# Expert-overflow bookkeeping and the residual/down-bias setup moved into the first expert's gate/up pass, with new PSUM scratch banks

A Trainium2 kernel in raw Bass, reviewed for correctness before it was run.

## The reference

~~~python
import jax, jax.numpy as jnp
from jax import lax
import numpy as np
D_MODEL = 1024
BATCH = 1
SEQ = 256
DEPTH = 1
N_MEM = 256
MEM_HEADS = 4
MEM_HEAD_DIM = 128
MEM_WIDTH = MEM_HEADS * MEM_HEAD_DIM
GDN_HEADS = 4
GDN_HEAD_DIM = 128
GDN_WIDTH = GDN_HEADS * GDN_HEAD_DIM
GDN_CONV = 4
GDN_CHUNK = 64
CONV_WIDTH = 512
SHORT_CONV = 3
N_BRANCH = 3
N_EXPERTS = 32
TOP_K = 4
D_FF_EXPERT = 1024
SWIGLU_LIMIT = 7.0
SWIGLU_ALPHA = 1.702
MOE_BLOCK = 256
LN_EPS = 1e-5
RMS_EPS = 1e-6
DEEPNORM_ALPHA = (2 * DEPTH) ** 0.25
DEEPNORM_BETA = (8 * DEPTH) ** -0.25
IN_SPLIT_SIZES = (3 * GDN_WIDTH, GDN_HEADS, GDN_HEADS, GDN_WIDTH,
                  CONV_WIDTH, CONV_WIDTH, CONV_WIDTH, MEM_WIDTH, N_BRANCH * D_MODEL)
D_IN_PROJ = 3 * GDN_WIDTH + 2 * GDN_HEADS + GDN_WIDTH + 3 * CONV_WIDTH + MEM_WIDTH + N_BRANCH * D_MODEL
kernel_name = 'hybrid_gdn_shortconv_memxattn_moe_deepnorm'
def layer_norm(x, g, b):
    xf = x.astype(jnp.float32)
    mu = jnp.mean(xf, axis=-1, keepdims=True)
    var = jnp.mean(jnp.square(xf - mu), axis=-1, keepdims=True)
    y = (xf - mu) * lax.rsqrt(var + LN_EPS) * g.astype(jnp.float32) + b.astype(jnp.float32)
    return y.astype(x.dtype)
def l2_normalize(x):
    return x * lax.rsqrt(jnp.sum(jnp.square(x), axis=-1, keepdims=True) + RMS_EPS)
def causal_depthwise_conv(x, w):
    k_w = w.shape[0]
    return lax.conv_general_dilated(
        x, w[:, None, :].astype(x.dtype), window_strides=(1,), padding=[(k_w - 1, 0)],
        dimension_numbers=('NWC', 'WIO', 'NWC'), feature_group_count=x.shape[-1])
def gated_delta_rule_chunked(q, k, v, g, beta):
    b_, h_, t_, dk = q.shape
    dv = v.shape[-1]
    nc = t_ // GDN_CHUNK
    def chunks(t):
        return t.reshape(b_, h_, nc, GDN_CHUNK, *t.shape[3:])
    q, k, v, g, beta = chunks(q), chunks(k), chunks(v), chunks(g), chunks(beta)
    g_cum = jnp.cumsum(g, axis=-1)
    pos = jnp.arange(GDN_CHUNK)
    causal = pos[:, None] >= pos[None, :]
    strict = pos[:, None] > pos[None, :]
    decay = jnp.exp(jnp.where(causal, g_cum[..., :, None] - g_cum[..., None, :], -jnp.inf))
    k_beta = k * beta[..., None]
    kk = jnp.where(strict, jnp.einsum('bhnid,bhnjd->bhnij', k_beta, k) * decay, 0.0)
    rhs = jnp.concatenate([v * beta[..., None], k_beta * jnp.exp(g_cum)[..., None]], axis=-1)
    sol = lax.linalg.triangular_solve(kk + jnp.eye(GDN_CHUNK, dtype=kk.dtype), rhs,
                                      left_side=True, lower=True, unit_diagonal=True)
    u, k_cum = sol[..., :dv], sol[..., dv:]
    qk = jnp.einsum('bhnid,bhnjd->bhnij', q, k) * decay
    q_dec = q * jnp.exp(g_cum)[..., None]
    k_end = k * jnp.exp(g_cum[..., -1:] - g_cum)[..., None]
    chunk_dec = jnp.exp(g_cum[..., -1])
    def step(state, inp):
        u_c, kc_c, qk_c, qd_c, ke_c, cd_c = inp
        v_new = u_c - jnp.einsum('bhcd,bhde->bhce', kc_c, state)
        o_c = jnp.einsum('bhcd,bhde->bhce', qd_c, state) + jnp.einsum('bhij,bhje->bhie', qk_c, v_new)
        state = state * cd_c[..., None, None] + jnp.einsum('bhcd,bhce->bhde', ke_c, v_new)
        return state, o_c
    xs = tuple(jnp.moveaxis(t, 2, 0) for t in (u, k_cum, qk, q_dec, k_end, chunk_dec))
    s0 = jnp.zeros((b_, h_, dk, dv), jnp.float32)
    _, o = lax.scan(step, s0, xs)
    return jnp.moveaxis(o, 0, 2).reshape(b_, h_, t_, dv)
def token_mixer(x, mem, w_in, conv_qkv, conv_mix, a_log, dt_bias, gdn_norm, w_mem_kv, w_br, w_o):
    b_, t_, _ = x.shape
    f32 = jnp.float32
    split_idx = np.cumsum(IN_SPLIT_SIZES)[:-1].tolist()
    proj = x @ w_in
    qkv, a, bt, z, xc, gb, gc, qm, gl = jnp.split(proj, split_idx, axis=-1)
    qkv = jax.nn.silu(causal_depthwise_conv(qkv, conv_qkv)).astype(f32)
    q, k, v = jnp.split(qkv, 3, axis=-1)
    def heads(t):
        return t.reshape(b_, t_, GDN_HEADS, GDN_HEAD_DIM).transpose(0, 2, 1, 3)
    q = l2_normalize(heads(q)) * (GDN_HEAD_DIM ** -0.5)
    k = l2_normalize(heads(k))
    v = heads(v)
    g = -(jnp.exp(a_log.astype(f32)) * jax.nn.softplus(a.astype(f32) + dt_bias.astype(f32)))
    g = g.transpose(0, 2, 1)
    beta = jax.nn.sigmoid(bt.astype(f32)).transpose(0, 2, 1)
    o = gated_delta_rule_chunked(q, k, v, g, beta).transpose(0, 2, 1, 3)
    o = o * lax.rsqrt(jnp.mean(jnp.square(o), axis=-1, keepdims=True) + RMS_EPS) * gdn_norm.astype(f32)
    zz = z.reshape(b_, t_, GDN_HEADS, GDN_HEAD_DIM).astype(f32)
    y_a = (o * jax.nn.silu(zz)).reshape(b_, t_, GDN_WIDTH).astype(x.dtype)
    y_b = gb * causal_depthwise_conv(gc * xc, conv_mix)
    kv = mem @ w_mem_kv
    km, vm = jnp.split(kv, 2, axis=-1)
    qh = qm.reshape(b_, t_, MEM_HEADS, MEM_HEAD_DIM)
    km = km.reshape(b_, -1, MEM_HEADS, MEM_HEAD_DIM)
    vm = vm.reshape(b_, -1, MEM_HEADS, MEM_HEAD_DIM)
    s = jnp.einsum('bthd,bmhd->bhtm', qh, km).astype(f32) * (MEM_HEAD_DIM ** -0.5)
    p = jax.nn.softmax(s, axis=-1).astype(x.dtype)
    y_m = jnp.einsum('bhtm,bmhd->bthd', p, vm).reshape(b_, t_, MEM_WIDTH)
    gates = jax.nn.sigmoid(gl.reshape(b_, t_, N_BRANCH, D_MODEL))
    merged = (gates[:, :, 0] * (y_a @ w_br[0])
              + gates[:, :, 1] * (y_b @ w_br[1])
              + gates[:, :, 2] * (y_m @ w_br[2]))
    return merged @ w_o
def moe_ffn(x, w_router, b_router, w_gate_up, b_gate_up, w_down, b_down):
    b_, t_, d_ = x.shape
    n_tok = b_ * t_
    xt = x.reshape(n_tok, d_)
    logits = (xt @ w_router + b_router).astype(jnp.float32)
    top_logits, top_idx = lax.top_k(logits, TOP_K)
    top_w = jax.nn.softmax(top_logits, axis=-1).astype(x.dtype)
    n_assign = n_tok * TOP_K
    flat_e = top_idx.reshape(n_assign)
    flat_tok = jnp.arange(n_assign, dtype=jnp.int32) // TOP_K
    flat_w = top_w.reshape(n_assign)
    order = jnp.argsort(flat_e)
    sorted_e = flat_e[order]
    counts = jnp.bincount(flat_e, length=N_EXPERTS)
    padded = (counts + MOE_BLOCK - 1) // MOE_BLOCK * MOE_BLOCK
    pad_end = jnp.cumsum(padded)
    pad_start = pad_end - padded
    start = jnp.cumsum(counts) - counts
    dest = pad_start[sorted_e] + jnp.arange(n_assign, dtype=jnp.int32) - start[sorted_e]
    n_blocks = (n_assign + N_EXPERTS * (MOE_BLOCK - 1) + MOE_BLOCK - 1) // MOE_BLOCK
    n_slots = n_blocks * MOE_BLOCK
    slot_tok = jnp.zeros((n_slots,), jnp.int32).at[dest].set(flat_tok[order])
    slot_w = jnp.zeros((n_slots,), x.dtype).at[dest].set(flat_w[order])
    block_e = jnp.minimum(jnp.searchsorted(pad_end, jnp.arange(n_blocks) * MOE_BLOCK, side='right'),
                          N_EXPERTS - 1)
    def expert_block(args):
        tok, wgt, e = args
        xb = xt[tok]
        gu = xb @ w_gate_up[e] + b_gate_up[e]
        gate, up = jnp.split(gu, 2, axis=-1)
        gate = jnp.minimum(gate, SWIGLU_LIMIT)
        up = jnp.clip(up, -SWIGLU_LIMIT, SWIGLU_LIMIT)
        h = (up + 1.0) * (gate * jax.nn.sigmoid(gate * SWIGLU_ALPHA))
        return (h @ w_down[e] + b_down[e]) * wgt[:, None]
    ys = lax.map(expert_block, (slot_tok.reshape(n_blocks, MOE_BLOCK),
                                slot_w.reshape(n_blocks, MOE_BLOCK), block_e))
    out = jax.ops.segment_sum(ys.reshape(n_slots, d_), slot_tok, num_segments=n_tok)
    return out.reshape(b_, t_, d_)
def setup_inputs(seed: int = 0) -> dict:
    key = jax.random.key(seed)
    ks = jax.random.split(key, 24)
    f32 = jnp.float32
    L = DEPTH
    def nrm(k, shape, scale):
        return jax.random.normal(k, shape, f32) * scale
    dt = jnp.exp(jax.random.uniform(ks[7], (L, GDN_HEADS), f32, float(np.log(1e-3)), float(np.log(1e-1))))
    return {
        'x': nrm(ks[0], (BATCH, SEQ, D_MODEL), 1.0),
        'mem': nrm(ks[1], (BATCH, N_MEM, D_MODEL), 1.0),
        'ln0_g': 1.0 + nrm(ks[2], (D_MODEL,), 0.02),
        'ln0_b': nrm(ks[3], (D_MODEL,), 0.02),
        'w_in': nrm(ks[4], (L, D_MODEL, D_IN_PROJ), D_MODEL ** -0.5),
        'conv_qkv': nrm(ks[5], (L, GDN_CONV, 3 * GDN_WIDTH), GDN_CONV ** -0.5),
        'conv_mix': nrm(ks[6], (L, SHORT_CONV, CONV_WIDTH), SHORT_CONV ** -0.5),
        'a_log': jnp.log(jax.random.uniform(ks[8], (L, GDN_HEADS), f32, 1.0, 16.0)),
        'dt_bias': dt + jnp.log(-jnp.expm1(-dt)),
        'gdn_norm': 1.0 + nrm(ks[9], (L, GDN_HEAD_DIM), 0.02),
        'w_mem_kv': nrm(ks[10], (L, D_MODEL, 2 * MEM_WIDTH), D_MODEL ** -0.5),
        'w_br': nrm(ks[11], (L, N_BRANCH, GDN_WIDTH, D_MODEL), GDN_WIDTH ** -0.5),
        'w_o': nrm(ks[12], (L, D_MODEL, D_MODEL), DEEPNORM_BETA * D_MODEL ** -0.5),
        'ln1_g': 1.0 + nrm(ks[13], (L, D_MODEL), 0.02),
        'ln1_b': nrm(ks[14], (L, D_MODEL), 0.02),
        'w_router': nrm(ks[15], (L, D_MODEL, N_EXPERTS), D_MODEL ** -0.5),
        'b_router': nrm(ks[16], (L, N_EXPERTS), 0.01),
        'w_gate_up': nrm(ks[17], (L, N_EXPERTS, D_MODEL, 2 * D_FF_EXPERT), D_MODEL ** -0.5),
        'b_gate_up': nrm(ks[18], (L, N_EXPERTS, 2 * D_FF_EXPERT), 0.01),
        'w_down': nrm(ks[19], (L, N_EXPERTS, D_FF_EXPERT, D_MODEL), DEEPNORM_BETA * D_FF_EXPERT ** -0.5),
        'b_down': nrm(ks[20], (L, N_EXPERTS, D_MODEL), 0.01),
        'ln2_g': 1.0 + nrm(ks[21], (L, D_MODEL), 0.02),
        'ln2_b': nrm(ks[22], (L, D_MODEL), 0.02),
    }
def reference(x, mem, ln0_g, ln0_b, w_in, conv_qkv, conv_mix, a_log, dt_bias, gdn_norm,
              w_mem_kv, w_br, w_o, ln1_g, ln1_b, w_router, b_router, w_gate_up, b_gate_up,
              w_down, b_down, ln2_g, ln2_b):
    h = layer_norm(x, ln0_g, ln0_b)
    for l in range(DEPTH):
        mix = token_mixer(h, mem, w_in[l], conv_qkv[l], conv_mix[l], a_log[l], dt_bias[l],
                          gdn_norm[l], w_mem_kv[l], w_br[l], w_o[l])
        h = layer_norm(DEEPNORM_ALPHA * h + mix, ln1_g[l], ln1_b[l])
        ffn = moe_ffn(h, w_router[l], b_router[l], w_gate_up[l], b_gate_up[l], w_down[l], b_down[l])
        h = layer_norm(DEEPNORM_ALPHA * h + ffn, ln2_g[l], ln2_b[l])
    return h
_drawn_inputs = setup_inputs
def setup_inputs(seed=0):
    import zlib
    import numpy as np
    out = dict(_drawn_inputs(seed))
    spreads = {}
    factors = {'gdn_norm': 4.293,
     'b_router': 2.933,
     'b_gate_up': 8.0,
     'b_down': 8.0,
     'ln2_g': 2.751,
     'ln2_b': 2.828}
    for name, (base, spread) in spreads.items():
        noise = np.random.default_rng([zlib.crc32(name.encode()), seed]).standard_normal(out[name].shape)
        drawn = base * np.exp(spread * noise) if base else spread * noise
        out[name] = __import__('jax').numpy.asarray(drawn.astype(out[name].dtype))
    for name, factor in factors.items():
        out[name] = (out[name] * factor).astype(out[name].dtype)
    return out
~~~

## The kernel before

This version passed the check below.

Parts that the change does not touch are left out, as marked.

~~~python
from contextlib import ExitStack
import concourse.bass as bass
from concourse import mybir
F32 = mybir.dt.float32
F32R = mybir.dt.float32r
I32 = mybir.dt.int32
U32 = mybir.dt.uint32
BF16 = mybir.dt.bfloat16
ALU = mybir.AluOpType
ACT = mybir.ActivationFunctionType
AX = mybir.AxisListType
P = 128
D = 1024
T = 256
NT = T // P
KD = D // P
H = 4
DH = 128
W = H * DH
NMEM = 256
CHUNK = 64
NPB = NT * H
LEVELS = 6
NE = 32
TOPK = 4
FF = 1024
CAP = 64
EXTRA = T * TOPK // CAP
ITEMS = NE + EXTRA + 1
SLOT = 4096
RAW = 3
PIECE = SLOT // 4
SPLITS = 3
EC = 6
RING = 10
ROUND = 5
ROUNDS = (NE - 2) // ROUND
assert ROUND * EC % RING == 0 and ROUNDS * ROUND == NE - 2
LN_EPS = 1e-5
RMS_EPS = 1e-6
ALPHA = 2 ** 0.25
LIMIT = 7.0
SWIGLU_ALPHA = 1.702
NOT_HERE = 1000.0
BIG = 1e30
C_QKV, C_AB = 0, 3 * W
C_Z = C_AB + 2 * H
C_XC, C_GB, C_GC, C_QM = C_Z + W, C_Z + 2 * W, C_Z + 3 * W, C_Z + 4 * W
C_GL = C_Z + 5 * W
MIXER_SLOTS = (
# ... lines 51 to 56 left out
N_MIX = len(MIXER_SLOTS)
GDN_STEPS = (
# ... lines 59 to 120 left out
SCHEDULE, PIECES_OF = mixer_schedule()
NOT_UNITS = ("g", "prep", "ln", "ya", "sum hi", "sum", "soft", "log decay")
UNITS = [s for s in SCHEDULE if s[0] not in NOT_UNITS]
BANKS = 3
def hybrid_layer(nc, x, mem, ln0_g, ln0_b, w_in, conv_qkv, conv_mix, a_log, dt_bias, gdn_norm,
                 w_mem_kv, w_br, w_o, ln1_g, ln1_b, w_router, b_router, w_gate_up, b_gate_up,
                 w_down, b_down, ln2_g, ln2_b, out):
    with ExitStack() as ctx:
        def sb(name, shape, dt=F32, scope=ctx):
            return scope.enter_context(nc.sbuf_tensor(name, shape, dt))
        def sem(name):
            return ctx.enter_context(nc.semaphore(name))
        ROW_MIX = 4 * 3 * H
        ROW_NORM = ROW_MIX + 3 * H
        ROW_G = ROW_NORM + 1
        ROW_B, N_ROWS = ROW_G + KD, ROW_G + 2 * KD
        ps = [ctx.enter_context(nc.psum_tensor(f"bank{n}", [P, 512], F32)) for n in range(8)]
# ... lines 138 to 188 left out
        EARLY = 22000
        e = Space(sb("early", [P, EARLY], scope=early), EARLY)
        R = 1024
# ... lines 192 to 201 left out
        LT = e.new(NPB, P)
# ... lines 203 to 212 left out
        DEAD = e.used
# ... lines 214 to 219 left out
        GATED = e.used
# ... lines 221 to 225 left out
        LATE = 36670
        l = Space(sb("late", [P, LATE]), LATE)
        first_slots = [l.new(SLOT) for _ in range(3)]
        bgu, bdown = l.new(FF), l.new(D)
        lnp1 = l.new(2, D)
        assert l.used <= DEAD
# ... lines 232 to 234 left out
        h_tok = gate1
        slot_iota, part_iota, e_iota = l.new(P), l.new(P), l.new(NE)
        e_row = l.new(CAP)
        onehot, onehot_w = l.new(NT, CAP), l.new(NT, P)
        ranks, weights, ids = l.new(NT, ITEMS), l.new(NT, ITEMS), l.new(ITEMS)
        logits, el, mask = l.new(NT, NE), l.new(NT, NE), l.new(NT, NE)
        top_v, top_f, top_e = l.new(NT, 8), l.new(NT, 8), l.new(NT, 8)
        r_neg, r_sum, r_rec = l.new(NT), l.new(NT), l.new(NT)
        q16, sel, selb = l.new(EXTRA), l.new(EXTRA), l.new(EXTRA)
        cnt, ext, ext2 = l.new(1), l.new(1), l.new(1)
        assert l.used <= GATED, (l.used, GATED)
        hidT = lnp1[:, 0, 0:512].rearrange("p (a b) -> p a b", b=P)
        y_tok = lnp1[:, 0, 512:1024]
        scatter = lnp1[:, 1, 0:T]
        weightT = lnp1[:, 1, T:2 * T]
        sig1 = lnp1[:, 1, 512:1024]
        rankT = sig1[:, 0:T]
        late_slots = [l.new(SLOT) for _ in range(4)]
        x1T = l.at(l.used - KD * T, KD, T)
        X_COLS = [slice(2 * P * (b // 2) + b % 2, 2 * P * (b // 2 + 1), 2) for b in range(4)]
        RING_SLOTS = [raw[:, n, :] for n in range(RAW)] + first_slots + late_slots
# ... lines 256 to 264 left out
        piece_in = [sem(f"piece_in{n}") for n in range(4)]
        raw_in = [sem(f"raw_in{n}") for n in range(RAW)]
        first_in = [sem(f"first_in{n}") for n in range(3)]
        late_in = [sem(f"late_in{n}") for n in range(4)]
        split_hi = sem("split_hi")
        split_lo = {"dve": sem("split_lo_dve"), "pool": sem("split_lo_pool")}
        joint_piece = sem("joint_piece")
        bank_full = [sem(f"bank_full{n}") for n in range(BANKS)]
        bank_free = [sem(f"bank_free{n}") for n in range(BANKS)]
        bank_hi = sem("bank_hi")
        x1_ready = sem("x1_ready")
        consts, pads = sem("consts"), sem("pads")
        cols_turned, cols_ready = sem("cols_turned"), sem("cols_ready")
        pool_chain, dve_chain, act_chain = sem("pool_chain"), sem("dve_chain"), sem("act_chain")
        ln_var, ln_root, ln_done = sem("ln_var"), sem("ln_root"), sem("ln_done")
        conv_done, silu_done = sem("conv_done"), sem("silu_done")
        g_pe, g_dve, g_act, g_pool = sem("g_pe"), sem("g_dve"), sem("g_act"), sem("g_pool")
        ab_split, ab_act, ab_dve = sem("ab_split"), sem("ab_act"), sem("ab_dve")
        g_dve_scal, g_dve_sq = sem("g_dve_scal"), sem("g_dve_sq")
        att_max, att_p = sem("att_max"), sem("att_p")
        gate_used = sem("gate_used")
        yb_ready, yb_hi, yb_split = sem("yb_ready"), sem("yb_hi"), sem("yb_split")
        ya_ready, ya_hi, ya_split = sem("ya_ready"), sem("ya_hi"), sem("ya_split")
        sum_ready, sum_hi, sum_split = sem("sum_ready"), sem("sum_hi"), sem("sum_split")
        r_max, r_exp, r_mask, r_sel, r_cols, r_items = (sem(n) for n in (
            "r_max", "r_exp", "r_mask", "r_sel", "r_cols", "r_items"))
        moe_consts = sem("moe_consts")
        onehots, gathered, tokens_in = sem("onehots"), sem("gathered"), sem("tokens_in")
        rows_copied, x_turned = sem("rows_copied"), sem("x_turned")
        chunks_used = sem("chunks_used")
        gu_done, gate_cut, sig_done, hid_done = sem("gu_done"), sem("gate_cut"), sem("sig_done"), sem("hid_done")
        gate_done, gate_sig, up_cut = sem("gate_done"), sem("gate_sig"), sem("up_cut")
        hid_turned, hid_copied = sem("hid_turned"), sem("hid_copied")
        down_done, y_copied = sem("down_done"), sem("y_copied")
        sc_turned, sc_copied, half_done = sem("sc_turned"), sem("sc_copied"), sem("half_done")
        half_out, out_stored = sem("half_out"), sem("out_stored")
        unit_at = {u: n for n, u in enumerate(UNITS)}
        def bank_of(u):
            return unit_at[u] % BANKS
        def turn_of(u):
            return unit_at[u] // BANKS + 1
        piece_end, joint = {}, 0
        for u in UNITS:
            for q in PIECES_OF.get(u, []):
                if len(PIECES_OF[u]) == 4 and q < PIECES_OF[u][3]:
                    joint += 1
                    piece_end[q] = (joint_piece, joint)
                else:
                    v = u[:-1] + (1,) if u[0] in ("vm", "wo") else u
                    piece_end[q] = (bank_full[bank_of(v)], turn_of(v))
        LO_ENGINE = ["dve" if q < 2 else "pool" if q % 2 == 0 or MIXER_SLOTS[q // 4][0] == "br" else "dve" for q in range(4 * N_MIX)]
        def lo_engine(q):
            return LO_ENGINE[q]
        def lo_count(q, who=None):
            return LO_ENGINE[:q + 1].count(who or LO_ENGINE[q])
        def piece_views(q):
# ... lines 321 to 332 left out
        GP, GD, GA = {}, {}, {}
# ... lines 334 to 342 left out
        def act_gdn(act, name):
# ... lines 344 to 355 left out
            elif name == "tokens":
# ... lines 357 to 361 left out
                ins.then_inc(g_act, 1)
            elif name.startswith("lx") and name != "lx0":
                act.wait_ge(g_pe, GP[name])
                for n in range(2):
# ... lines 366 to 485 left out
        def dve_gdn(v, name, step):
# ... lines 487 to 490 left out
            if name == "scalars":
                v.wait_ge(g_pe, GP[name])
                step(d.tensor_copy(gcum, ps[3][:, 0:NPB].rearrange("p (t h) -> p t h", t=NT)))
                d.tensor_tensor(kend_s, ps[3][:, NPB:2 * NPB].rearrange("p (t h) -> p t h", t=NT), gcum,
                                ALU.subtract).then_inc(g_dve, 1)
            elif name == "decay":
                v.wait_ge(g_pe, GP[name])
# ... lines 498 to 583 left out
            elif name == "olen":
                v.wait_ge(g_act, GA["state3"])
                of = o_tok.rearrange("p t (h n) -> p (t h) n", h=H)
                step(d.tensor_tensor(LT, of, of, ALU.mult))
                d.tensor_reduce(o_ss, LT, AX.X, ALU.add).then_inc(g_dve, 1)
                v.wait_ge(g_act, GA[name])
                step(d.reciprocal(o_rs, o_rs))
# ... lines 591 to 605 left out
        def prep_lo(eng, ops, q, who):
            if lo_engine(q) == who:
                src, hi, lo = piece_views(q)
                eng.wait_ge(split_hi, q + 1)
                ops.tensor_tensor(lo, src, as_f32(hi), ALU.subtract).then_inc(split_lo[who], 1)
        def slot_dma(sp, n):
            kind, c = MIXER_SLOTS[n]
# ... lines 613 to 635 left out
        RING_IN = raw_in + first_in + late_in
        MIXER_FILLS = [len(range(r or RAW, N_MIX, RAW)) if r < RAW else 0 for r in range(RING)]
# ... lines 638 to 653 left out
        EARLY_CHUNKS = {15: 3, 16: 4, 17: 5}
        block = ctx.enter_context(nc.Block())
        @block.sync
        def _(sp):
# ... lines 658 to 683 left out
            for r in range(2):
                sp.dma_start(bgu[NE * r:NE * (r + 1), :], b_gate_up[0, :, FF * r:FF * (r + 1)]).then_inc(ebias_in, 16)
            sp.dma_start(bdown[0:NE, :], b_down[0]).then_inc(ebias_in, 16)
            bcast(lnp1[:, 0, :], ln1_g.broadcast_to([P, D]), lnp_in[1])
            bcast(lnp1[:, 1, :], ln1_b.broadcast_to([P, D]), lnp_in[1])
# ... lines 689 to 709 left out
            bcast(lnp2[:, 1, :], ln2_b.broadcast_to([P, D]), lnp_in[2])
            sp.wait_ge(r_items, 1)
            n_items = sp.value_load(count_i[0:1, 0:1], min_val=NE, max_val=NE + EXTRA)
            with sp.If_ne(sp.to_reg(n_items), NE):
# ... lines 714 to 727 left out
        def _(pool):
# ... lines 729 to 764 left out
            MASK_LEVEL = {("g", "tokens"): 0}
# ... lines 766 to 788 left out
            eng.memset(weights, 0.0)
            eng.memset(ids, 0.0).then_inc(moe_consts, 1)
            pool.wait_ge(lnp_in[1], 32)
            for t in range(NT):
                pool.wait_ge(bank_full[bank_of(("x1T", t, 1))], turn_of(("x1T", t, 1)))
                step(eng.tensor_tensor(hx[:, t, :], hx[:, t, :], lnp1[:, 0, :], ALU.mult))
                eng.tensor_tensor(hx[:, t, :], hx[:, t, :], lnp1[:, 1, :], ALU.add).then_inc(x1_ready, 1)
        @block.scalar
        def _(act):
# ... lines 798 to 813 left out
            for s in SCHEDULE:
# ... lines 815 to 906 left out
                elif kind == "logits":
                    t = s[1]
                    act.wait_ge(r_max, t + 1)
                    a.activation(el[:, t, :], logits[:, t, :], ACT.Exp, bias=r_neg[:, t:t + 1])
                    a.activation(top_e[:, t, 0:TOPK], top_v[:, t, 0:TOPK], ACT.Exp,
                                 bias=r_neg[:, t:t + 1], accum_out=r_sum[:, t:t + 1]).then_inc(r_exp, 1)
                elif kind == "g":
                    act_gdn(act, s[1])
# ... lines 915 to 926 left out
            item(0)
            act.wait_ge(r_items, 1)
            n_items = act.value_load(count_i[0:1, 0:1], min_val=NE, max_val=NE + EXTRA)
            with act.Fori(1, n_items) as i:
# ... lines 931 to 934 left out
        def _(pe):
# ... lines 936 to 945 left out
            def project(s, rhs_hi, rhs_lo, c=0, nk=KD):
# ... lines 947 to 950 left out
                ins.then_inc(bank_full[bank_of(s)], 1)
            def project_rows(s, lhs_hi, lhs_lo, sums=False):
                both = [s, s[:-1] + (1,)]
                for j, q in enumerate(PIECES_OF[s]):
# ... lines 955 to 966 left out
                    if j < 3:
                        ins.then_inc(joint_piece, 1)
            def residual(t):
                for c in range(2):
                    mm(ps[4 + 2 * t + c][:, :], alpha_ident[:], hx[:, t, c * 512:(c + 1) * 512],
# ... lines 972 to 976 left out
            for s in SCHEDULE:
# ... lines 978 to 1009 left out
                elif kind == "ab":
                    pe.wait_ge(rows_in, 80)
                    tr(ps[3][:, 0:N_ROWS], small_rows[:, :], ident[0:N_ROWS, 0:N_ROWS]).then_inc(cols_turned, 1)
                    wait_copied(pe, "hT", 4)
                    pe.wait_ge(ab_split, 2)
# ... lines 1015 to 1031 left out
                elif kind == "pT":
                    pe.wait_ge(att_p, s[1] + 1)
                    for m in range(2):
                        for t in range(NT):
                            ins = tr(bk[:, m * T + t * P:m * T + (t + 1) * P], probs[:, s[1], t, m * P:(m + 1) * P], ident[:])
                    ins.then_inc(bank_full[b], 1)
                elif kind == "ym":
# ... lines 1039 to 1063 left out
                elif kind == "rank":
                    pe.wait_ge(x1_ready, 1)
                    residual(0)
                    pe.wait_ge(r_mask, 1)
                    mm(bk[:, 0:NE], before[:], mask[:, 0, :], start=True, stop=True)
                    mm(bk[:, NE:2 * NE], ones[:], mask[:, 0, :], start=True, stop=False)
                    mm(bk[:, NE:2 * NE], before[:], mask[:, 1, :], start=False, stop=True)
                    for t in range(NT):
                        ins = mm(bk[0:NE, 2 * NE:2 * NE + 1], mask[:, t, :], ones[:, 0:1], start=(t == 0), stop=(t == 1))
                    ins.then_inc(bank_full[b], 1)
            def gather():
# ... lines 1075 to 1079 left out
            def turn_tokens(i):
                pe.wait_ge(rows_copied, i + 1)
                for b in range(4):
                    ins = tr(ps[0][:, b * P:(b + 1) * P], x_tok[:, X_COLS[b]], ident[:])
                ins.then_inc(x_turned, 1)
            def bias():
                for c in range(2):
                    for n in range(2):
                        rows = slice(NE * n, NE * (n + 1))
                        mm(ps[1 + n][64 * c:64 * c + 64, :], e_row[rows, :], bgu[rows, 512 * c:512 * (c + 1)],
                           start=True, stop=False)
            def gate_up(i, places, first=False):
                pe.wait_ge(tokens_in, i + 1)
                bias()
                for q in range(4):
                    slot, landed, count = places[q]
                    pe.wait_ge(landed, count)
                    w = slot.rearrange("p (k n) -> p k n", k=2)
                    for at, bk in ((0, ps[1]), (FF, ps[2])):
                        for kk in range(2):
                            k = 2 * q + kk
                            for c in range(2):
                                ins = mm(bk[64 * c:64 * c + 64, :], x_slotT[:, k % 4, 64 * (k // 4):64 * (k // 4) + 64],
                                         w[:, kk, at + 512 * c:at + 512 * (c + 1)], start=False, stop=(k == KD - 1))
                        if q == 3 and at == 0:
                            ins.then_inc(gate_done, 1)
                    ins.then_inc(chunks_used if q < 3 else gu_done, 1)
                    if q == 0 and not first:
                        turn_scatter(i - 1)
                    if q == 1:
                        pe.wait_ge(onehots, i + 2)
                        gather()
            def turn_hidden(i):
                pe.wait_ge(hid_done, i + 1)
                for c in range(4):
                    ins = tr(ps[3][:, c * P:(c + 1) * P], h_tok[:, c:4 * P:4], ident[:])
                ins.then_inc(hid_turned, 1)
            def down(i, places):
                pe.wait_ge(hid_copied, i + 1)
                for q in range(2):
                    slot, landed, count = places[4 + q]
                    pe.wait_ge(landed, count)
                    w = slot.rearrange("p (k n) -> p k n", k=4)
                    for kk in range(4):
                        for c in range(2):
                            ins = mm(ps[3][64 * c:64 * c + 64, :], hidT[:, kk, 64 * q:64 * q + 64],
                                     w[:, kk, c * 512:(c + 1) * 512], start=(q == 0 and kk == 0),
                                     stop=(q == 1 and kk == 3))
                    ins.then_inc(chunks_used if q < 1 else down_done, 1)
            def turn_scatter(i):
                pe.wait_ge(y_copied, 2 * i + 2)
                for t in range(NT):
                    ins = tr(ps[3][:, t * P:(t + 1) * P], onehot_w[:, t, :], ident[:])
                ins.then_inc(sc_turned, 1)
            def scatter_tile(t, done=None):
                for c in range(2):
                    ins = mm(ps[4 + 2 * t + c][:, :], scatter[64 * c:64 * c + 64, t * P:(t + 1) * P],
                             y_tok[64 * c:64 * c + 64, :], start=False, stop=True, skip_group_check=True)
                    if done is not None:
                        ins.then_inc(done, 1)
            def scatter_add(i):
                pe.wait_ge(sc_copied, i + 1)
                for t in range(NT):
                    scatter_tile(t)
            pe.wait_ge(bank_free[bank_of(("rank", 0))], turn_of(("rank", 0)))
            keep_warm(6)
            pe.wait_ge(onehots, 1)
            pe.wait_ge(x1_ready, 2)
            pe.wait_ge(ebias_in, 48)
            gather()
            turn_tokens(0)
            gate_up(0, item_places(0), first=True)
            for t in range(NT):
                tr(ps[7][0:NE, t * P:(t + 1) * P], ranks[:, t, 0:NE], ident[:])
            for t in range(NT):
                ins = tr(ps[7][0:NE, T + t * P:T + (t + 1) * P], weights[:, t, 0:NE], ident[:])
            ins.then_inc(r_cols, 1)
            turn_hidden(0)
            turn_tokens(1)
            mm(ps[6][0:NE, 0:1], before[0:NE, 0:NE], ext[0:NE, :], start=True, stop=True)
            mm(ps[6][:, 1:2], ones[0:NE, :], ext[0:NE, :], start=True, stop=True).then_inc(r_cols, 1)
            down(0, item_places(0))
            pe.wait_ge(r_sel, 1)
            for t in range(NT):
                o = ps[6][:, t * EXTRA:(t + 1) * EXTRA]
                mm(o, rankT[0:NE, t * P:(t + 1) * P], sel[0:NE, :], start=True, stop=False)
                mm(o, ones[0:NE, :], selb[0:NE, :], start=False, stop=True)
            for t in range(NT):
                mm(ps[6][:, (2 + t) * EXTRA:(3 + t) * EXTRA], weightT[0:NE, t * P:(t + 1) * P], sel[0:NE, :],
                   start=True, stop=True)
            mm(ps[6][:, 4 * EXTRA:5 * EXTRA], part_iota[0:NE, :], sel[0:NE, :], start=True,
               stop=True).then_inc(r_cols, 1)
            pe.wait_ge(r_items, 1)
            residual(1)
            for t in range(NT):
                for c in range(2):
                    mm(ps[4 + 2 * t + c][:, :], weightT[0:NE, t * P:(t + 1) * P], bdown[0:NE, 512 * c:512 * (c + 1)],
                       start=False, stop=True, skip_group_check=True)
            n_items = pe.value_load(count_i[0:1, 0:1], min_val=NE, max_val=NE + EXTRA)
            def item(i, places):
                gate_up(i, places)
                scatter_add(i - 1)
                turn_hidden(i)
                turn_tokens(i + 1)
                down(i, places)
            with pe.Fori(0, ROUNDS) as j:
                for u in range(ROUND):
                    item(ROUND * j + (1 + u), item_places(1 + u, j))
            with pe.Fori(NE - 1, n_items) as i:
                item(i, further_places(i))
            pe.wait_ge(tokens_in, n_items + 1)
            for t in range(NT):
                ins = tr(ps[0][:, t * P:(t + 1) * P], onehot_w[:, t, :], ident[:])
            ins.then_inc(sc_turned, 1)
            pe.wait_ge(sc_copied, n_items)
            pe.wait_ge(y_copied, 2 * n_items)
            for t in range(NT):
                scatter_tile(t, half_done)
        @block.vector
        def _(v):
            d = nc.vector
            chain = [0]
# ... lines 1202 to 1205 left out
            def half_stats(t, c):
                return d.bn_stats(ln_stats[t][c], hx[:, t, 512 * c:512 * c + 512])
            def normalise(n, t, params=None):
                xt = hx[:, t, :]
                both = tiny.at(12 * t, 12)
# ... lines 1211 to 1213 left out
                v.wait_ge(ln_var, NT * n + t + 1)
                if params is None:
                    ins = d.tensor_scalar(xt, xt, ln_mv[:, t, 0:1], ln_rstd[:, t:t + 1], ALU.subtract, ALU.mult)
                else:
                    step(d.scalar_tensor_tensor(out=xt, in0=xt, scalar=ln_mv[:, t, 0:1], in1=params[:, 0, :],
                                                op0=ALU.subtract, op1=ALU.mult))
                    ins = d.scalar_tensor_tensor(out=xt, in0=xt, scalar=ln_rstd[:, t:t + 1], in1=params[:, 1, :],
                                                 op0=ALU.mult, op1=ALU.add)
                ins.then_inc(ln_done, 1)
                v.wait_ge(ln_done, NT * n + t + 1)
            hi_parts = 0
            for s in SCHEDULE:
# ... lines 1226 to 1232 left out
                if kind == "ln":
                    n, t = s[1:]
                    if n == 0:
# ... lines 1236 to 1241 left out
                        if t == 1:
                            v.wait_ge(ab_in, 16)
                            step(d.tensor_copy(w_ab_hi[:], w_ab))
                            d.tensor_tensor(w_ab_lo[:], w_ab, as_f32(w_ab_hi[:]), ALU.subtract).then_inc(ab_split, 2)
                    else:
                        normalise(1, t)
                    continue
                if kind == "ya":
                    v.wait_ge(ya_hi, 1)
                    d.tensor_tensor(src_lo[:, 0:H, :], yaT, as_f32(src_hi[:, 0:H, :]), ALU.subtract).then_inc(ya_split, 1)
                    continue
                if kind == "log decay":
# ... lines 1254 to 1268 left out
                if kind == "sum":
                    c = s[1]
                    v.wait_ge(sum_hi, c + 1)
                    d.tensor_tensor(act_lo[:, c, :], merged[:, c, :], as_f32(act_hi[:, c, :]), ALU.subtract).then_inc(sum_split, 1)
                    continue
                if kind == "sum hi":
# ... lines 1275 to 1279 left out
                if kind in ("memT", "hT", "ym"):
# ... lines 1281 to 1289 left out
                    else:
                        hi, lo = (p[:, s[1], :] for p in (src_hi, src_lo))
                        src = bk[:, 0:T]
                    d.tensor_tensor(lo, src, as_f32(hi), ALU.subtract).then_inc(free, 1)
                elif kind == "qkv":
                    c = s[1]
# ... lines 1296 to 1343 left out
                elif kind == "qm" and s[1] == 1:
                    v.wait_ge(yb_hi, 1)
                    d.tensor_tensor(src_lo[:, H:2 * H, :], xc, as_f32(src_hi[:, H:2 * H, :]), ALU.subtract).then_inc(yb_split, 1)
                elif kind == "score":
                    full()
                    h = s[1]
                    step(d.tensor_reduce(s_max[:, h, :], bk[:, :].rearrange("p (t m) -> p t m", t=NT), AX.X, ALU.max))
                    d.tensor_scalar(s_neg[:, h, :], s_max[:, h, :], -DH ** -0.5, None, ALU.mult).then_inc(att_max, 1)
                elif kind == "br":
                    full()
# ... lines 1354 to 1358 left out
                    else:
                        gt = gates[:, c, :]
                        d.tensor_tensor(gt, bk[:, 0:T], gt, ALU.mult).then_inc(free, 1)
                        v.wait_ge(free, turn_of(s))
                        d.tensor_tensor(m, m, gt, ALU.add).then_inc(gate_used if b == 1 else sum_ready, 1)
                elif kind == "wo":
                    full()
                    n, t = s[1:]
                    o = hx[:, t, 512 * n:512 * n + 512]
                    d.scalar_tensor_tensor(out=o, in0=o, scalar=ALPHA, in1=bk[:, :], op0=ALU.mult, op1=ALU.add).then_inc(free, 1)
                    v.wait_ge(free, turn_of(s))
                    step(half_stats(t, n))
                elif kind == "x1T" and s[2] == 1:
                    full()
                    t = s[1]
                    for k in range(4, KD):
                        ins = d.tensor_scalar(x1T[:, k, t * P:(t + 1) * P], bk[:, (k - 4) * P:(k - 3) * P],
                                              small_cols[:, ROW_G + k:ROW_G + k + 1], small_cols[:, ROW_B + k:ROW_B + k + 1],
                                              ALU.mult, ALU.add)
                    ins.then_inc(free, 1)
                elif kind == "logits":
# ... lines 1380 to 1383 left out
                    full()
                    d.tensor_tensor(logits[:, t, :], bk[:, 0:NE], br_bc[:], ALU.add).then_inc(free, 1)
                    v.wait_ge(free, turn_of(s))
                    step(d.max(top_v[:, t, :], logits[:, t, :]))
                    step(d.max_index(top_i[:, t, :], top_v[:, t, :], logits[:, t, :]))
                    d.tensor_scalar(r_neg[:, t:t + 1], top_v[:, t, 0:1], -1.0, None, ALU.mult).then_inc(r_max, 1)
                    step(d.tensor_copy(top_f[:, t, :], top_i[:, t, :]))
                    step(d.tensor_scalar(mask[:, t, :], e_iota, top_f[:, t, 0:1], None, ALU.is_equal))
                    for k in range(1, TOPK):
                        ins = d.scalar_tensor_tensor(out=mask[:, t, :], in0=e_iota, scalar=top_f[:, t, k:k + 1],
                                                     in1=mask[:, t, :], op0=ALU.is_equal, op1=ALU.add)
                        if k < TOPK - 1 or t == 0:
                            step(ins)
                    if t == 1:
                        ins.then_inc(r_mask, 1)
                        v.wait_ge(r_mask, 1)
                        v.wait_ge(r_exp, 2)
                        step(d.reciprocal(r_rec, r_sum))
                        for u in range(NT):
                            step(d.scalar_tensor_tensor(out=weights[:, u, 0:NE], in0=el[:, u, :], scalar=r_rec[:, u:u + 1],
                                                        in1=mask[:, u, :], op0=ALU.mult, op1=ALU.mult))
                        step(d.tensor_copy(ids[:, 0:NE], e_iota))
                elif kind == "rank":
                    full()
                    for t in range(NT):
                        step(d.scalar_tensor_tensor(out=ranks[:, t, 0:NE], in0=mask[:, t, :], scalar=-NOT_HERE,
                                                    in1=bk[:, t * NE:(t + 1) * NE], op0=ALU.mult, op1=ALU.add))
                    step(d.tensor_scalar(ranks[:, :, 0:NE], ranks[:, :, 0:NE], NOT_HERE, None, ALU.add))
                    d.tensor_copy(cnt[0:NE, :], bk[0:NE, 2 * NE:2 * NE + 1]).then_inc(free, 1)
                    v.wait_ge(free, turn_of(s))
            def expert_row(i):
                return d.tensor_scalar(e_row[0:2 * NE, :], part_iota[0:2 * NE, 0:CAP], ids[0:2 * NE, bass.ds(i, 1)], None,
                                       ALU.is_equal)
            def one_hots(i):
                for t in range(NT):
                    ins = d.tensor_scalar(onehot[:, t, :], slot_iota[:, 0:CAP], ranks[:, t, bass.ds(i, 1)], None, ALU.is_equal)
                ins.then_inc(onehots, 1)
            def weighted_one_hots(i):
                for t in range(NT):
                    d.tensor_scalar(onehot_w[:, t, :], slot_iota, ranks[:, t, bass.ds(i, 1)],
                                    weights[:, t, bass.ds(i, 1)], ALU.is_equal, ALU.mult)
            def copy_tokens():
                d.tensor_copy(x_slotT.rearrange("p a b -> p (a b)"), ps[0][:, :]).then_inc(tokens_in, 1)
            def hidden(i):
                v.wait_ge(gate_done, i + 1)
                d.tensor_scalar(gate1, ps[1][:, :], LIMIT, None, ALU.min).then_inc(gate_cut, 1)
                v.wait_ge(sig_done, i + 1)
                d.tensor_tensor(gate1, gate1, sig1, ALU.mult).then_inc(gate_sig, 1)
                v.wait_ge(gu_done, i + 1)
                d.tensor_scalar(up1, ps[2][:, :], LIMIT, -LIMIT, ALU.min, ALU.max).then_inc(up_cut, 1)
                v.wait_ge(gate_sig, i + 1)
                v.wait_ge(up_cut, i + 1)
                d.scalar_tensor_tensor(out=h_tok, in0=up1, scalar=1.0, in1=gate1, op0=ALU.add, op1=ALU.mult).then_inc(hid_done, 1)
            def copy_y(i):
                v.wait_ge(down_done, i + 1)
                d.tensor_copy(y_tok[64:128, :], ps[3][64:128, :]).then_inc(y_copied, 1)
            def copy_scatter(i):
                v.wait_ge(sc_turned, i + 1)
                d.tensor_copy(scatter, ps[3][:, 0:T]).then_inc(sc_copied, 1)
            expert_row(0)
            one_hots(0)
            v.wait_ge(x_turned, 1)
            copy_tokens()
            step(d.tensor_scalar(ext[0:NE, :], cnt[0:NE, :], float(CAP), None, ALU.is_gt))
            for b in (2, 3):
                step(d.tensor_scalar(ext2[0:NE, :], cnt[0:NE, :], float(CAP * b), None, ALU.is_gt))
                step(d.tensor_tensor(ext[0:NE, :], ext[0:NE, :], ext2[0:NE, :], ALU.add))
            one_hots(1)
            weighted_one_hots(0)
            hidden(0)
            expert_row(1)
            v.wait_ge(x_turned, 2)
            copy_tokens()
            v.wait_ge(r_cols, 2)
            step(d.tensor_copy(rankT[0:NE, :], ps[7][0:NE, 0:T]))
            step(d.tensor_copy(weightT[0:NE, :], ps[7][0:NE, T:2 * T]))
            step(d.tensor_scalar(q16[0:NE, :], e_iota[0:NE, 0:EXTRA], ps[6][0:NE, 0:1], None, ALU.subtract))
            step(d.tensor_scalar(sel[0:NE, :], q16[0:NE, :], ext[0:NE, :], None, ALU.is_lt))
            step(d.scalar_tensor_tensor(out=sel[0:NE, :], in0=q16[0:NE, :], scalar=0.0, in1=sel[0:NE, :],
                                        op0=ALU.is_ge, op1=ALU.mult))
            step(d.tensor_scalar(q16[0:NE, :], q16[0:NE, :], 1.0, -float(CAP), ALU.add, ALU.mult))
            step(d.tensor_tensor(selb[0:NE, :], q16[0:NE, :], sel[0:NE, :], ALU.mult))
            d.tensor_scalar(count_i[0:1, :], ps[6][0:1, 1:2], float(NE), None, ALU.add).then_inc(r_sel, 1)
            v.wait_ge(r_cols, 3)
            step(d.tensor_copy(ranks[:, :, NE:NE + EXTRA], ps[6][:, 0:2 * EXTRA].rearrange("p (t n) -> p t n", t=NT)))
            step(d.tensor_copy(weights[:, :, NE:NE + EXTRA], ps[6][:, 2 * EXTRA:4 * EXTRA].rearrange("p (t n) -> p t n", t=NT)))
            step(d.tensor_copy(ids[:, NE:NE + EXTRA], ps[6][:, 4 * EXTRA:5 * EXTRA]))
            d.tensor_copy(ids_i[0:1, :], ids[0:1, :]).then_inc(r_items, 1)
            v.wait_ge(r_items, 1)
            copy_y(0)
            n_items = v.value_load(count_i[0:1, 0:1], min_val=NE, max_val=NE + EXTRA)
            with v.Fori(1, n_items) as i:
                one_hots(i + 1)
                copy_scatter(i - 1)
                weighted_one_hots(i)
                hidden(i)
                expert_row(i + 1)
                v.wait_ge(x_turned, i + 2)
                copy_tokens()
                copy_y(i)
            v.wait_ge(sc_turned, n_items)
            d.tensor_copy(scatter, ps[0][:, 0:T]).then_inc(sc_copied, 1)
            v.wait_ge(lnp_in[2], 32)
            for t in range(NT):
                for c in range(2):
                    v.wait_ge(half_done, 2 * t + c + 1)
                    ins = d.bn_stats(ln_stats[t][c], ps[4 + 2 * t + c][:, :])
                step(ins)
                d.bn_aggr(ln_mv[:, t, :], tiny.at(12 * t, 12)).then_inc(ln_var, 1)
            for t in range(NT):
                v.wait_ge(ln_var, NT * 2 + t + 1)
                v.wait_ge(ln_root, NT * 2 + t + 1)
                step(d.reciprocal(ln_rstd[:, t:t + 1], ln_std[:, t:t + 1]))
                for c in range(2):
                    o = hx[:, t, 512 * c:512 * c + 512]
                    step(d.scalar_tensor_tensor(out=o, in0=ps[4 + 2 * t + c][:, :], scalar=ln_mv[:, t, 0:1],
                                                in1=lnp2[:, 0, 512 * c:512 * c + 512], op0=ALU.subtract, op1=ALU.mult))
                    d.scalar_tensor_tensor(out=o, in0=o, scalar=ln_rstd[:, t:t + 1],
                                           in1=lnp2[:, 1, 512 * c:512 * c + 512], op0=ALU.mult, op1=ALU.add).then_inc(half_out, 1)
_INS = ['x', 'mem', 'ln0_g', 'ln0_b', 'w_in', 'conv_qkv', 'conv_mix', 'a_log', 'dt_bias', 'gdn_norm',
        'w_mem_kv', 'w_br', 'w_o', 'ln1_g', 'ln1_b', 'w_router', 'b_router', 'w_gate_up', 'b_gate_up',
        'w_down', 'b_down', 'ln2_g', 'ln2_b']
_OUTS = [((1, T, D), 'float32')]
def kernel(**inputs):
# ... lines 1508 to 1510 left out
    from concourse.bass_utils import run_bass_kernel_spmd as _run
    nc = _bacc.Bacc("TRN2", target_bir_lowering=False, num_devices=1)
    arrays, args = {}, []
    for name in _INS:
        a = _np.ascontiguousarray(inputs[name])
        arrays[f"in_{name}_dram"] = a
        args.append(nc.dram_tensor(f"in_{name}_dram", a.shape, _mybir.dt.from_np(a.dtype), kind="ExternalInput").ap())
    for i, (shape, dtype) in enumerate(_OUTS):
        dt = _mybir.dt.from_np(_np.dtype(dtype))
        args.append(nc.dram_tensor(f"out_{i}_dram", shape, dt, kind="ExternalOutput").ap())
# ... lines 1521 to 1524 left out
~~~

## The change

The rank and weight transposes, the count of further items, the further items' ranks, and the second residual plus down-bias matmuls used to run after expert 0's gate/up pass, partly after its down projection. The change interleaves them with expert 0's four gate/up weight chunks, so that TensorE does them between chunks and the item count is known earlier. Scratch moves from banks 6 and 7 to banks 3 and 0, so the residual for token tile 1 can go into banks 6 and 7 at once. VectorE computes `ext` first and announces it on a new semaphore `r_ext`. It then finishes the ranks before `hidden(0)`.

~~~diff
--- before.py
+++ after.py
@@ -285,10 +285,10 @@
         gate_used = sem("gate_used")
         yb_ready, yb_hi, yb_split = sem("yb_ready"), sem("yb_hi"), sem("yb_split")
         ya_ready, ya_hi, ya_split = sem("ya_ready"), sem("ya_hi"), sem("ya_split")
         sum_ready, sum_hi, sum_split = sem("sum_ready"), sem("sum_hi"), sem("sum_split")
-        r_max, r_exp, r_mask, r_sel, r_cols, r_items = (sem(n) for n in (
-            "r_max", "r_exp", "r_mask", "r_sel", "r_cols", "r_items"))
+        r_max, r_exp, r_mask, r_sel, r_cols, r_items, r_ext = (sem(n) for n in (
+            "r_max", "r_exp", "r_mask", "r_sel", "r_cols", "r_items", "r_ext"))
         moe_consts = sem("moe_consts")
         onehots, gathered, tokens_in = sem("onehots"), sem("gathered"), sem("tokens_in")
         rows_copied, x_turned = sem("rows_copied"), sem("x_turned")
         chunks_used = sem("chunks_used")
@@ -1103,13 +1103,42 @@
                                          w[:, kk, at + 512 * c:at + 512 * (c + 1)], start=False, stop=(k == KD - 1))
                         if q == 3 and at == 0:
                             ins.then_inc(gate_done, 1)
                     ins.then_inc(chunks_used if q < 3 else gu_done, 1)
-                    if q == 0 and not first:
-                        turn_scatter(i - 1)
+                    if q == 0:
+                        turn_ranks() if first else turn_scatter(i - 1)
                     if q == 1:
+                        if first:
+                            further_ranks()
                         pe.wait_ge(onehots, i + 2)
                         gather()
+                    if q == 2 and first:
+                        second_bias()
+            def turn_ranks():
+                for t in range(NT):
+                    tr(ps[3][0:NE, t * P:(t + 1) * P], ranks[:, t, 0:NE], ident[:])
+                for t in range(NT):
+                    tr(ps[0][0:NE, t * P:(t + 1) * P], weights[:, t, 0:NE], ident[:])
+                pe.wait_ge(r_ext, 1)
+                mm(ps[3][0:NE, T:T + 1], before[0:NE, 0:NE], ext[0:NE, :], start=True, stop=True)
+                mm(ps[3][:, T + 1:T + 2], ones[0:NE, :], ext[0:NE, :], start=True, stop=True).then_inc(r_cols, 1)
+            def further_ranks():
+                pe.wait_ge(r_sel, 1)
+                for t in range(NT):
+                    o = ps[3][:, t * EXTRA:(t + 1) * EXTRA]
+                    mm(o, rankT[0:NE, t * P:(t + 1) * P], sel[0:NE, :], start=True, stop=False)
+                    mm(o, ones[0:NE, :], selb[0:NE, :], start=False, stop=True)
+                for t in range(NT):
+                    mm(ps[3][:, (2 + t) * EXTRA:(3 + t) * EXTRA], weightT[0:NE, t * P:(t + 1) * P], sel[0:NE, :],
+                       start=True, stop=True)
+                mm(ps[3][:, 4 * EXTRA:5 * EXTRA], part_iota[0:NE, :], sel[0:NE, :], start=True,
+                   stop=True).then_inc(r_cols, 1)
+            def second_bias():
+                residual(1)
+                for t in range(NT):
+                    for c in range(2):
+                        mm(ps[4 + 2 * t + c][:, :], weightT[0:NE, t * P:(t + 1) * P], bdown[0:NE, 512 * c:512 * (c + 1)],
+                           start=False, stop=True, skip_group_check=True)
             def turn_hidden(i):
                 pe.wait_ge(hid_done, i + 1)
                 for c in range(4):
                     ins = tr(ps[3][:, c * P:(c + 1) * P], h_tok[:, c:4 * P:4], ident[:])
@@ -1148,34 +1177,12 @@
             pe.wait_ge(ebias_in, 48)
             gather()
             turn_tokens(0)
             gate_up(0, item_places(0), first=True)
-            for t in range(NT):
-                tr(ps[7][0:NE, t * P:(t + 1) * P], ranks[:, t, 0:NE], ident[:])
-            for t in range(NT):
-                ins = tr(ps[7][0:NE, T + t * P:T + (t + 1) * P], weights[:, t, 0:NE], ident[:])
-            ins.then_inc(r_cols, 1)
             turn_hidden(0)
             turn_tokens(1)
-            mm(ps[6][0:NE, 0:1], before[0:NE, 0:NE], ext[0:NE, :], start=True, stop=True)
-            mm(ps[6][:, 1:2], ones[0:NE, :], ext[0:NE, :], start=True, stop=True).then_inc(r_cols, 1)
             down(0, item_places(0))
-            pe.wait_ge(r_sel, 1)
-            for t in range(NT):
-                o = ps[6][:, t * EXTRA:(t + 1) * EXTRA]
-                mm(o, rankT[0:NE, t * P:(t + 1) * P], sel[0:NE, :], start=True, stop=False)
-                mm(o, ones[0:NE, :], selb[0:NE, :], start=False, stop=True)
-            for t in range(NT):
-                mm(ps[6][:, (2 + t) * EXTRA:(3 + t) * EXTRA], weightT[0:NE, t * P:(t + 1) * P], sel[0:NE, :],
-                   start=True, stop=True)
-            mm(ps[6][:, 4 * EXTRA:5 * EXTRA], part_iota[0:NE, :], sel[0:NE, :], start=True,
-               stop=True).then_inc(r_cols, 1)
             pe.wait_ge(r_items, 1)
-            residual(1)
-            for t in range(NT):
-                for c in range(2):
-                    mm(ps[4 + 2 * t + c][:, :], weightT[0:NE, t * P:(t + 1) * P], bdown[0:NE, 512 * c:512 * (c + 1)],
-                       start=False, stop=True, skip_group_check=True)
             n_items = pe.value_load(count_i[0:1, 0:1], min_val=NE, max_val=NE + EXTRA)
             def item(i, places):
                 gate_up(i, places)
                 scatter_add(i - 1)
@@ -1441,36 +1448,39 @@
                 v.wait_ge(sc_turned, i + 1)
                 d.tensor_copy(scatter, ps[3][:, 0:T]).then_inc(sc_copied, 1)
             expert_row(0)
             one_hots(0)
-            v.wait_ge(x_turned, 1)
-            copy_tokens()
             step(d.tensor_scalar(ext[0:NE, :], cnt[0:NE, :], float(CAP), None, ALU.is_gt))
             for b in (2, 3):
                 step(d.tensor_scalar(ext2[0:NE, :], cnt[0:NE, :], float(CAP * b), None, ALU.is_gt))
-                step(d.tensor_tensor(ext[0:NE, :], ext[0:NE, :], ext2[0:NE, :], ALU.add))
+                ins = d.tensor_tensor(ext[0:NE, :], ext[0:NE, :], ext2[0:NE, :], ALU.add)
+                if b == 2:
+                    step(ins)
+            ins.then_inc(r_ext, 1)
+            weighted_one_hots(0)
+            v.wait_ge(x_turned, 1)
+            copy_tokens()
             one_hots(1)
-            weighted_one_hots(0)
-            hidden(0)
-            expert_row(1)
-            v.wait_ge(x_turned, 2)
-            copy_tokens()
-            v.wait_ge(r_cols, 2)
-            step(d.tensor_copy(rankT[0:NE, :], ps[7][0:NE, 0:T]))
-            step(d.tensor_copy(weightT[0:NE, :], ps[7][0:NE, T:2 * T]))
-            step(d.tensor_scalar(q16[0:NE, :], e_iota[0:NE, 0:EXTRA], ps[6][0:NE, 0:1], None, ALU.subtract))
+            v.wait_ge(r_cols, 1)
+            step(d.tensor_copy(rankT[0:NE, :], ps[3][0:NE, 0:T]))
+            step(d.tensor_copy(weightT[0:NE, :], ps[0][0:NE, 0:T]))
+            step(d.tensor_scalar(q16[0:NE, :], e_iota[0:NE, 0:EXTRA], ps[3][0:NE, T:T + 1], None, ALU.subtract))
             step(d.tensor_scalar(sel[0:NE, :], q16[0:NE, :], ext[0:NE, :], None, ALU.is_lt))
             step(d.scalar_tensor_tensor(out=sel[0:NE, :], in0=q16[0:NE, :], scalar=0.0, in1=sel[0:NE, :],
                                         op0=ALU.is_ge, op1=ALU.mult))
             step(d.tensor_scalar(q16[0:NE, :], q16[0:NE, :], 1.0, -float(CAP), ALU.add, ALU.mult))
             step(d.tensor_tensor(selb[0:NE, :], q16[0:NE, :], sel[0:NE, :], ALU.mult))
-            d.tensor_scalar(count_i[0:1, :], ps[6][0:1, 1:2], float(NE), None, ALU.add).then_inc(r_sel, 1)
-            v.wait_ge(r_cols, 3)
-            step(d.tensor_copy(ranks[:, :, NE:NE + EXTRA], ps[6][:, 0:2 * EXTRA].rearrange("p (t n) -> p t n", t=NT)))
-            step(d.tensor_copy(weights[:, :, NE:NE + EXTRA], ps[6][:, 2 * EXTRA:4 * EXTRA].rearrange("p (t n) -> p t n", t=NT)))
-            step(d.tensor_copy(ids[:, NE:NE + EXTRA], ps[6][:, 4 * EXTRA:5 * EXTRA]))
+            d.tensor_scalar(count_i[0:1, :], ps[3][0:1, T + 1:T + 2], float(NE), None, ALU.add).then_inc(r_sel, 1)
+            v.wait_ge(r_cols, 2)
+            step(d.tensor_copy(ranks[:, :, NE:NE + EXTRA], ps[3][:, 0:2 * EXTRA].rearrange("p (t n) -> p t n", t=NT)))
+            step(d.tensor_copy(weights[:, :, NE:NE + EXTRA], ps[3][:, 2 * EXTRA:4 * EXTRA].rearrange("p (t n) -> p t n", t=NT)))
+            step(d.tensor_copy(ids[:, NE:NE + EXTRA], ps[3][:, 4 * EXTRA:5 * EXTRA]))
             d.tensor_copy(ids_i[0:1, :], ids[0:1, :]).then_inc(r_items, 1)
             v.wait_ge(r_items, 1)
+            hidden(0)
+            expert_row(1)
+            v.wait_ge(x_turned, 2)
+            copy_tokens()
             copy_y(0)
             n_items = v.value_load(count_i[0:1, 0:1], min_val=NE, max_val=NE + EXTRA)
             with v.Fori(1, n_items) as i:
                 one_hots(i + 1)
~~~

## The check

The check is the build for the chip, then a run in the instruction-level simulator with its race detector on. The run must end, and the outputs must be finite and agree with the reference within bounds. The ways it can end:

A. it passes
B. a data race: two accesses to the same memory (SBUF, PSUM or DRAM) that nothing orders, a PSUM bank conflict among them
C. a semaphore race: a wait that different increments can meet, or an increment or clear that is not ordered with a wait and can change what the wait sees
D. deadlock or hang: instructions wait on each other for ever, whether the build finds the cycle, the simulator stops, or the run times out
E. NaN or inf turns up in an output or on the way
F. wrong values: finite, but they differ from the reference by more than the check allows
G. a read of memory that was never written or still holds another tile's data, or an access out of bounds
H. the build refuses the kernel: no space, an operand or instruction that the hardware rules do not allow, or a check of the builder such as low-precision accumulation
I. the chip stops the program with an error

## The review, before the run

**Bank 0 (most exposed).** `turn_ranks` writes transposed weights into `ps[0][0:NE, 0:T]` after chunk 0.
- The previous content is expert 0's tokens. VectorE copies them out in `copy_tokens()`, and `gate_up` opens with `pe.wait_ge(tokens_in, i + 1)`, so the write is ordered.
- VectorE reads the bank into `weightT` after `r_cols` 1, under `step`.
- The next writer should be `gather()`, whose body is not shown. It cannot sensibly use bank 3: in later trips it is ordered only after `onehots`, not after `copy_scatter`. Bank 0 therefore fits.
- It runs after `further_ranks`, which begins `pe.wait_ge(r_sel, 1)`. `r_sel` follows the stepped `weightT` copy, so this is safe.

**Bank 3.**
- Rank transposes fill columns 0..255; the two count products land in columns 256 and 257.
- A later `start=True` clears written-bits, not data, and nothing accumulates onto the rank transposes or the count products.
- VectorE reads columns 0..257 before `r_sel`. TensorE then overwrites columns 0..79 (5 × EXTRA, with EXTRA = 16).
- VectorE reads those after `r_cols` 2 and before `r_items`.
- The next writer, `turn_hidden(0)`, waits `hid_done` 1, and `hidden(0)` now sits after `r_items` on VectorE.
- Earlier mixer readers of bank 3 precede `onehots` 1 and `rows_copied` 1, both waited before `gate_up(0)`.

**Banks 1 and 2.** Their groups stay open across the inserted work, but every inserted matmul targets another bank, so their written-bits survive. `turn_scatter` already interleaves this way.

**Banks 4–7.**
- `residual(1)` needs tile 1 of `hx`. `pe.wait_ge(x1_ready, 2)` precedes the first gather.
- Banks 6 and 7 no longer hold scratch.
- The order residual, bias, then scatter adds is preserved. The first scatter add is in item 1.
- `bdown` is covered by `pe.wait_ge(ebias_in, 48)`.

**`rankT` inside `sig1`.**
- ScalarE overwrites `sig1` for expert 0 after `gate_cut` 1, which comes from `hidden(0)`.
- TensorE's reads of `rankT` end at `r_cols` 2. VectorE waits for that, reaches `r_items`, and only then issues `gate_cut`. The alias is safe.
- `weightT` occupies `lnp1[:, 1, T:2 * T]`, disjoint from `scatter` and `sig1`, so it survives until `second_bias` after chunk 2.
- GpSimd's reads of `lnp1` end at `x1_ready` 2, which TensorE waits for before it can raise `r_cols`.

**`ext` and `r_ext`.**
- The b = 2 add is stepped; the b = 3 add increments `r_ext` once.
- TensorE waits for 1. VectorE's own later read of `ext` is behind `r_cols` 1, which TensorE raises only after that wait.

**Semaphore counts.**
- `r_cols`: two increments, waits 1 then 2. The second increment is behind `r_sel`, which is behind the first wait.
- `r_sel`, `r_items` and `r_ext`: one increment each.
- `onehots`, `tokens_in`, `x_turned` and `chunks_used` keep their totals.

**Deadlock.**
- VectorE raises `r_ext` before any new wait, then needs `x_turned` 1, which precedes `gate_up(0)` on TensorE.
- TensorE waits `r_sel` after chunk 1; VectorE needs only `r_cols` 1 and `one_hots(1)`.
- `onehots` 2 is raised before VectorE waits `r_cols`.
- `hidden(0)` waits `gate_done`, which needs nothing from ScalarE after `rows_copied` 1. No cycle appears.

**Other reuse.**
- `one_hots(1)` still follows `x_turned` 1, so gather 0 has read `onehot`.
- `weighted_one_hots(0)` moves earlier. Its buffer lies between others in the late region that are already written by then, and its inputs were stepped in the logits and rank phases.
- `expert_row(1)` still follows `hidden(0)`, after `bias()` has read `e_row`.

**Shapes and numerics.** Each read column matches its new write column (`T`, `T + 1`, and `ps[0][0:NE, 0:T]`). The arithmetic is unchanged. Helpers defined after `gate_up` exist before its first call, and seven names unpack seven semaphores.

**Least trusted:** bank 0 between the weight transposes and the unseen `gather()`, then `rankT` within `sig1`.

Chances: A 88%, B 5%, C 1%, D 2%, E 0.5%, F 2%, G 0.5%, H 1%, I 0%.

Forecast: A.

## The result

The version passed the check. It also gave the right result on a Trainium2 chip.

## Which parts matter

Each of these was run through the same check:

- the change without its part at lines 1107 to 1112 (from `if q == 0 and not first:`) of the kernel before: deadlocked ("DeadlockException: Deadlock detected! / simulate(): machine quiescent with 36 timeline(s) still parked — deadlock: /   core 0 I-1328: parked on SemWait { wait: SyncWait { sync_type: semaphore, id: 184, ant_name: Some("gate_cut"), wait_mode: sem_ge_imm, wait_value: Some(1), wait_reg: None }, receive_overhead_ns: 8 }")
- the change without its part at lines 1152 to 1177 (from `for t in range(NT):`) of the kernel before: gave wrong values ("output 0 (1, 256, 1024): relative error 2.496e-02 (under 2e-2 is asked for); farthest at (0, 15, 978): 0.9398547410964966 for 0.463505357503891")
- the change without its part at lines 1450 to 1460 (from `step(d.tensor_tensor(ext[0:NE, :], ext[0:NE, :], ext2[0:NE, :], ALU.ad`) of the kernel before: failed with a data race ("RaceCondition: Single-core race (core 0) / WRITE(late) without proper synchronization with prior op READ(late) which is PE instruction #2312, but this WRITE is only synchronized with PE instructions through #2304. / Prior Instruction I-4001 :  PE Matmult out=[dt.float32@bank0_set+32768:[[512, 64], [1, 512]]] in=[dt.float32@hx_set+512:[[2048, 128], [1, 512]], dt.float32@late_set+18784:[[36670, 128], [1, 64]]] start_tensor_calc=True stop_tensor_calc=False tile_size=(128, 64) tile_position=(0, 64) ")

## Why

The change passes because each reused bank or buffer is handed over by a semaphore that is raised after the last access to its old contents.

**The one-hot buffer.**
- `one_hots(1)` overwrites `onehot`, which expert 0's gather reads. In the new order it still stands after `v.wait_ge(x_turned, 1)` and `copy_tokens()`. TensorE raises `x_turned` in `turn_tokens(0)`, behind that gather.
- The run without the part at lines 1450 to 1460 loses this order. The old wait is already deleted and the new one is missing.
- The tool reports a `WRITE(late)` against a matmul that reads 64 columns of `late_set` and part of `hx_set` and writes `bank0_set`. That is the shape of a gather matmul. The message does not name the write; by code order it is `one_hots(1)`.
- By reading, that version also never raises `r_ext` and would hang later. The run stopped at the race.

**The order around `hidden(0)`.**
- TensorE meets `pe.wait_ge(r_sel, 1)` after chunk 1, and raises `gate_done` only in chunk 3.
- VectorE raises `r_sel` before it reaches `hidden(0)`, which waits for `gate_done`.
- With `hidden(0)` left in its old place ahead of the `r_cols` wait, VectorE would wait for chunk 3 while TensorE waited for `r_sel` (not run).
- The run without the part at lines 1107 to 1112 shows the neighbouring case. No call raises `r_cols`, so VectorE cannot pass `v.wait_ge(r_cols, 1)`. `hidden(0)` stands below that line, so `gate_cut` is never raised, and the message shows a waiter parked on `gate_cut` at 1.

**Bank 0.**
- `turn_ranks` writes the weight transposes after `pe.wait_ge(tokens_in, i + 1)`, so the tokens have been copied out.
- VectorE reads them into `weightT` before it raises `r_sel`. `further_ranks()` waits for `r_sel` before `gather()` writes the bank again.
- `pe.wait_ge(onehots, i + 2)` would not be enough, because `one_hots(1)` comes before the `weightT` copy. Calling `gather()` ahead of `further_ranks()` would, by the printed code, lose the order (not run).

**Bank 3 and `rankT`.**
- VectorE's reads of columns 0 to 257 end at the instruction that raises `r_sel`. TensorE then writes columns 0 to 79.
- VectorE reads those behind `r_cols` 2. The next TensorE writer, `turn_hidden(0)`, waits for `hid_done`, raised in `hidden(0)`, which follows `r_items`.
- `rankT` lies in `sig1`. Its last matmul reads end at `r_cols` 2, and `gate_cut` 1 comes only afterwards.

**Banks 4 to 7.**
- Scratch has left banks 6 and 7, so `second_bias()` may fill them after chunk 2, behind `pe.wait_ge(x1_ready, 2)`.
- It must run once. With the old part at lines 1152 to 1177 kept, the output's relative error is 2.496e-02, farthest at token 15, which is in tile 0.
- In that version the bias matmuls run twice on banks 4 and 5, while `residual(0)` runs once. A doubled down-bias in tile 0 fits. This is inferred, since the start flags of `residual` are left out.

**Open groups in banks 1 and 2.** Every inserted matmul targets banks 0, 3 or 4 to 7. The Trainium skill's page "PSUM — Partial Sum Buffer" states that a group's first matmul clears written-bits only in its own bank, so the gate and up sums survive.

**Not settled.** The runs remove whole blocks, so no single wait is isolated. The evidence does not show whether any expert held more than 64 tokens, so the further-item numbers may have been trivial. No timing is shown.

## On a chip

The version gave the right result on a Trainium2 chip, which is stated for this version and not for other inputs or repeated runs. The check counts a PSUM bank conflict as a data race, and the chip does not arbitrate one: the skill's PSUM page says that two engines on one bank and quadrant at the same time raise an error and can get wrong data. For banks 0 and 3 that rests on the `tokens_in`, `r_cols`, `r_sel`, `r_items` and `hid_done` handovers in the code.

## The review in hindsight

The forecast was right. The deciding step was to follow bank 0 through `tokens_in`, `r_cols` and `r_sel` to the next `gather()`, and bank 3 through to `hid_done`, naming for each the wait behind which the next writer stands. The guess that `gather()` writes bank 0 is borne out by the race message, which prints `bank0_set` as the output of the matmul it names.

The line "`one_hots(1)` still follows `x_turned` 1, so gather 0 has read `onehot`" stood late in the list, although the run with lines 1450 to 1460 left as before fails on what appears to be this order.

The deadlock paragraph was thin. It says "`hidden(0)` waits `gate_done`, which needs nothing from ScalarE", but skips that `hidden(0)` also waits `sig_done`. It also does not say that `gate_done` comes after TensorE's `r_sel` wait, which is why `hidden(0)` had to move below the `r_sel` increment. The conclusion holds, but that link was missing.

## What to carry to other kernels

When work moves into the middle of another engine's pass, list each wait that the moved code adds and check that the other engine raises it before it waits for a later part of the same pass. Moving a block can also drop a wait that protected a different buffer: the run that lost `x_turned` 1 raced on memory in `late` with a matmul's read that nothing ordered before the write. When accumulation into a bank moves, check that the old copy is gone: the run that kept it gave finite but wrong values.
